# A change to a kernel

A Trainium2 kernel in Tile for eight cores. Each change is traced through the code before it is run; then its result is given, and at the end why.

## The inputs

From the reference program:

~~~python
D_MODEL = 2048
BATCH = 1
SEQ = 512
DEPTH = 1
GRID_W = 64
CTX_LEN = 256
MLA_HEADS = 8
MLA_NOPE = 128
MLA_ROPE = 64
MLA_QK_DIM = MLA_NOPE + MLA_ROPE
MLA_V = 128
MLA_Q_RANK = 512
MLA_KV_RANK = 256
NA_HEADS = 8
NA_HEAD_DIM = 128
NA_KH = 8
NA_KW = 16
MLA_OUT = MLA_HEADS * MLA_V
NA_WIDTH = NA_HEADS * NA_HEAD_DIM
MIX_WIDTH = MLA_OUT + NA_WIDTH
IN_MLA = MLA_Q_RANK + MLA_KV_RANK + MLA_ROPE
IN_WIDTH = IN_MLA + 3 * NA_WIDTH
N_EXPERTS = 16
EC_CAPACITY_FACTOR = 2
D_EXPERT = 1024
ROPE_THETA = 10000.0
EPS = 1e-6
Q_BLOCK = 128
N_MOD = 6
MLA_SCALE = MLA_QK_DIM ** -0.5
NA_SCALE = NA_HEAD_DIM ** -0.5
kernel_name = "hybrid_mla_natten_ec_moe_dit"
_drawn_inputs = setup_float32
def setup_float32(seed: int = 0) -> dict:
    key = jax.random.key(0)
    ks = jax.random.split(key, 32)
    f32 = jnp.float32
    D = D_MODEL
    def nrm(k, shape, scale):
        return jax.random.normal(k, shape, f32) * scale
    def gain(k, shape):
        return 1.0 + 0.02 * jax.random.normal(k, shape, f32)
    return {
        "x": nrm(ks[0], (BATCH, SEQ, D), 1.0),
        "c": nrm(ks[1], (BATCH, D), 1.0),
        "ctx": nrm(ks[2], (BATCH, CTX_LEN, D), 1.0),
        "c_ctx": nrm(ks[3], (D,), 1.0),
        "w_mod": nrm(ks[4], (DEPTH, D, N_MOD * D), 0.5 * D ** -0.5),
        "b_mod": nrm(ks[5], (DEPTH, N_MOD * D), 0.01),
        "g_norm1": gain(ks[6], (DEPTH, D)),
        "w_in": nrm(ks[7], (DEPTH, D, IN_WIDTH), D ** -0.5),
        "g_qa": gain(ks[8], (DEPTH, MLA_Q_RANK)),
        "w_qb": nrm(ks[9], (DEPTH, MLA_Q_RANK, MLA_HEADS * MLA_QK_DIM), MLA_Q_RANK ** -0.5),
        "g_kva": gain(ks[10], (DEPTH, MLA_KV_RANK)),
        "w_kvb": nrm(ks[11], (DEPTH, MLA_KV_RANK, MLA_HEADS * (MLA_NOPE + MLA_V)), MLA_KV_RANK ** -0.5),
        "g_q_mla": gain(ks[12], (DEPTH, MLA_QK_DIM)),
        "g_k_mla": gain(ks[13], (DEPTH, MLA_QK_DIM)),
        "g_q_na": gain(ks[14], (DEPTH, NA_HEAD_DIM)),
        "g_k_na": gain(ks[15], (DEPTH, NA_HEAD_DIM)),
        "rpb_na": nrm(ks[16], (DEPTH, NA_HEADS, 2 * NA_KH - 1, 2 * NA_KW - 1), 0.1),
        "g_out_mla": gain(ks[17], (DEPTH, MLA_OUT)),
        "g_out_na": gain(ks[18], (DEPTH, NA_WIDTH)),
        "w_out": nrm(ks[19], (DEPTH, MIX_WIDTH, D), MIX_WIDTH ** -0.5),
        "g_norm2": gain(ks[20], (DEPTH, D)),
        "w_router": nrm(ks[21], (DEPTH, D, N_EXPERTS), D ** -0.5),
        "w_gate": nrm(ks[22], (DEPTH, N_EXPERTS, D, D_EXPERT), D ** -0.5),
        "w_up": nrm(ks[23], (DEPTH, N_EXPERTS, D, D_EXPERT), D ** -0.5),
        "w_down": nrm(ks[24], (DEPTH, N_EXPERTS, D_EXPERT, D), D_EXPERT ** -0.5),
    }
def setup_float32(seed=0):
    import zlib
    import numpy as np
    out = dict(_drawn_inputs(seed))
    spreads = {}
    factors = {'b_mod': 3.359,
     'g_norm1': 8.0,
     'g_qa': 8.0,
     'g_kva': 8.0,
     'g_q_mla': 8.0,
     'g_k_mla': 8.0,
     'g_q_na': 8.0,
     'g_k_na': 8.0,
     'rpb_na': 8.0,
     'g_out_mla': 8.0,
     'g_out_na': 8.0,
     'g_norm2': 8.0}
    for name, (base, spread) in spreads.items():
        noise = np.random.default_rng([zlib.crc32(name.encode()), seed]).standard_normal(out[name].shape)
        drawn = base * np.exp(spread * noise) if base else spread * noise
        out[name] = __import__('jax').numpy.asarray(drawn.astype(out[name].dtype))
    for name, factor in factors.items():
        out[name] = (out[name] * factor).astype(out[name].dtype)
    return out
def setup_inputs():
    return {k: jnp.asarray(v).astype(jnp.bfloat16) for k, v in setup_float32(0).items()}
~~~

## The kernel

This version passes the check below. Parts that the changes do not touch are left out, as marked.

~~~python
import numpy as np
import ml_dtypes
import concourse.bass as bass
from concourse import mybir
BF = mybir.dt.bfloat16
H = mybir.dt.float16
F32 = mybir.dt.float32
A = mybir.AluOpType
AF = mybir.ActivationFunctionType
AX = mybir.AxisListType.X
EPS = 1e-6
ALL = ("core_a", "core_b", "hbm")
GRP = [list(range(8))]
def input_shard_spec():
    return {
        "w_qb": (None, None, ALL),
        "w_kvb": (None, None, ALL),
        "rpb_na": (None, ALL, None, None),
        "g_out_mla": (None, ALL),
        "g_out_na": (None, ALL),
        "w_out": (None, None, ALL),
        "g_norm2": (None, ALL),
# ... lines 23 to 26 left out
    }
def _tables():
    p = np.arange(128)
    inv = 10000.0 ** (-np.arange(16, dtype=np.float64) / 16)
# ... lines 31 to 35 left out
    ac = np.where(isrow, 0.0, c[None, :] * inv[f % 16][:, None])
    def ab(fn, sign):
        a = np.where(isrow, fn(ar) * sign, 0.0)
        b = np.where(isrow, 0.0, fn(ac) * sign)
        return np.concatenate([a, b], axis=1)
# ... lines 41 to 60 left out
    selm = np.zeros((8, 128, 2, 16), np.float32)
# ... lines 62 to 67 left out
class _Mem:
    SIZE = {BF: 2, H: 2, F32: 4}
    def __init__(self, pool, total):
        self.pool, self.holes, self.used = pool, [(0, total)], {}
    def alloc(self, shape, dt, name, top=False):
# ... lines 73 to 83 left out
        t = self.pool.tile(shape, dt, name=name, offset=off)
        self.used[t.tensor.name] = (off, off + n)
        return t
    def fits(self, n, spare=0):
        return any(b - a >= n for a, b in self.holes) and sum(b - a for a, b in self.holes) >= n + spare
    def free(self, *tiles):
        for t in tiles:
            self.holes.append(self.used.pop(t.tensor.name))
        self.holes.sort()
        out = []
        for a, b in self.holes:
            if out and out[-1][1] == a:
                out[-1] = (out[-1][0], b)
            else:
                out.append((a, b))
        self.holes = out
def kernel(tc, ins, outs):
    nc = tc.nc
    out = outs[0]
    rope_d, mask_d, selm_d = [nc.inline_tensor(a, name=n) for a, n in zip(_tables(), ("ropec", "maskc", "selmc"))]
# ... lines 104 to 106 left out
    with tc.sbuf_pool(name="all", bufs=1, reuse_waits="tile") as G, tc.tile_pool(name="dram", bufs=1, space=bass.MemoryType.DRAM) as DR, tc.psum_pool(name="ps", bufs=1) as PS:
        mem = _Mem(G, 206 * 1024)
        gt, free = mem.alloc, mem.free
        def b1(dt=F32, n=512):
            return PS.tile([128, n], dt, name="b1", tag="b1", bufs=4)
        def b2(n=1024):
            return PS.tile([128, n], F32, name="b2", tag="b2", bufs=2)
        def after(ins_, dep):
            tc.add_manual_dep(ins_.ins, dep.ins.name, sync_dep, reason="order of the loads")
            return ins_
        line = []
        def queue(d):
            if len(line) >= 3:
                after(d, line[-3])
            line.append(d)
            return d
# ... lines 123 to 126 left out
        every_om = gt([128, 8, 260], F32, "every_om")
        every_l = gt([128, 8, 84], F32, "every_l")
        every_r = gt([128, 8, 8], H, "every_r")
        xsT = gt([128, 8, 2, 128], H, "xsT")
        shared = [every_mod, *every_h, every_p, every_on, every_om, every_l, every_r, xsT]
        prmA = gt([128, 128], BF, "prmA")
        prmB = gt([128, 128], BF, "prmB")
        nc.vector.memset(prmA[:], 0.0)
        nc.vector.memset(prmB[:], 0.0)
        bm = ins["b_mod"]
        nc.scalar.dma_start(out=prmA[0:16, :], in_=ins["c"][0, :].rearrange("(a b) -> a b", b=128))
        nc.scalar.dma_start(out=prmA[16:32, :], in_=ins["c_ctx"][:].rearrange("(a b) -> a b", b=128))
        nc.scalar.dma_start(out=prmA[36:52, :], in_=ins["g_norm1"][0, :].rearrange("(a b) -> a b", b=128))
        xt = gt([96, 2048], BF, "xt")
        wm = [gt([128, 16, 256], BF, f"wm{ch}") for ch in range(2)]
        for ch in range(2):
            nc.sync.dma_start(out=prmA[32 + 2 * ch:34 + 2 * ch, :], in_=bm[0, bass.ds(pid * 256 + 2048 * ch, 256)].rearrange("(a b) -> a b", b=128))
        nc.sync.dma_start(out=xt[0:64, :], in_=x[0, bass.ds(pid * 64, 64), :])
        nc.sync.dma_start(out=xt[64:96, :], in_=ctx[0, bass.ds(pid * 32, 32), :])
        def load_mod(ch, t, k0, k1):
            return nc.sync.dma_start(out=t[:, k0:k1, :], in_=w_mod[0, 128 * k0:128 * k1, bass.ds(pid * 256 + 2048 * ch, 256)].rearrange("(k p) c -> p k c", p=128))
        for k in (0, 8):
            for ch in range(2):
                load_mod(ch, wm[ch], k, k + 8)
        wi = gt([128, 16, 512], BF, "wi")
        def load_wi(i):
            off = (0, 832, 832 + 1024, 832 + 2048)[i]
            return nc.sync.dma_start(out=wi[:, :, 128 * i:128 * i + 128], in_=w_in[0, :, bass.ds(pid * 128 + off, 128)].rearrange("(k p) c -> p k c", p=128))
        load_wi(0)
        nc.gpsimd.dma_start(out=prmB[16:20, :], in_=ins["g_qa"][0, :].rearrange("(a b) -> a b", b=128))
        nc.gpsimd.dma_start(out=prmB[20:22, :], in_=ins["g_kva"][0, :].rearrange("(a b) -> a b", b=128))
        for i, nm in ((0, "g_q_mla"), (1, "g_k_mla")):
            g = ins[nm]
            nc.gpsimd.dma_start(out=prmB[22 + i:23 + i, :], in_=g[:, 0:128])
            nc.gpsimd.dma_start(out=prmB[24 + i:25 + i, 0:64], in_=g[:, 128:192])
        for i, nm in enumerate(("g_q_na", "g_k_na")):
            nc.gpsimd.dma_start(out=prmB[26 + i:27 + i, :], in_=ins[nm][:, :])
        for i, nm in enumerate(("g_out_mla", "g_out_na")):
# ... lines 165 to 168 left out
        padd = DR.tile([15, 64], BF, name="padd")
# ... lines 170 to 172 left out
        flipb = gt([128, 128], BF, "flipb")
        idh = gt([128, 128], H, "idh")
        ddh = gt([128, 128], H, "ddh")
        ddt = gt([128, 2, 128], H, "ddt")
        idf = gt([128, 128], F32, "idf")
        ones_b = gt([128, 128], BF, "ones_b")
        cst = gt([128, 8], F32, "cst")
        iotaE = gt([128, 64, 16], H, "iotaE")
        thr = gt([128, 4, 512], BF, "thr")
# ... lines 182 to 192 left out
        nc.gpsimd.iota(idi[:], pattern=[[1, 128]], base=-127, channel_multiplier=1, allow_small_or_imprecise_dtypes=True)
        nc.vector.tensor_scalar(flipb[:], idi[:], 0.0, None, A.is_equal)
        nc.vector.memset(ones_b[:], 1.0)
        for i, v in enumerate((EPS, EPS * EPS, float(np.log(192.0 ** -0.5)), float(np.log(128.0 ** -0.5)), 0.0)):
            nc.vector.memset(cst[:, i:i + 1], v)
        eps_c, eps2_c, ls192, ls128, zero_c = (cst[:, i:i + 1] for i in range(5))
        nc.gpsimd.iota(tid[:].rearrange("p (b r c) -> p b r c", b=4, r=8), pattern=[[16, 4], [64, 8], [1, 16]], base=0, channel_multiplier=0, allow_small_or_imprecise_dtypes=True)
        nc.gpsimd.iota(iotaE[:], pattern=[[1, 64], [0, 16]], base=0, channel_multiplier=0, allow_small_or_imprecise_dtypes=True)
        for b in range(4):
            nc.vector.scalar_tensor_tensor(out=tdx[:, b], in0=tid[:, 128 * b:128 * b + 128], scalar=1.0, in1=idf[:], op0=A.mult, op1=A.mult, accum_out=tcol[:, b:b + 1])
            nc.vector.tensor_scalar(thr[:, b, :], tid[:], tcol[:, b:b + 1], -2e-38, A.is_lt, A.mult)
        free(tid, tdx, tcol)
        def rsq(o, i, scale, eps, lbias, tmp):
            nc.scalar.activation(tmp, i, AF.Ln, bias=eps, scale=scale)
            nc.scalar.activation(o, tmp, AF.Exp, bias=lbias, scale=-0.5)
        colA = gt([128, 128], F32, "colA")
        colB = gt([128, 128], F32, "colB")
        rows = gt([1, 6, 256], BF, "rows")
        ropec = gt([128, 216], F32, "ropec_s")
        maskt = gt([128, 1280], BF, "maskt")
        selm = gt([128, 2, 16], F32, "selm")
        x_own = gt([128, 4, 256], BF, "x_own")
        wr = gt([128, 2, 16], BF, "wr")
        gate1 = gt([128, 256], F32, "gate1")
        sh2 = gt([128, 256], F32, "sh2")
        a2 = gt([128, 256], F32, "a2")
        gate2 = gt([128, 256], F32, "gate2")
        qa_c, kva_c = colB[:, 16:20], colB[:, 20:22]
        gqn, gkn, gqr, gkr, gqna, gkna, gom, gon = (colB[:, i:i + 1] for i in range(22, 30))
        experts = []
        pend = [("w_gate", j, c) if i == 0 else ("w_up", j, c) for j in range(2) for c in range(4) for i in range(2)]
        pend += [("w_down", j, c) for c in range(4) for j in range(2)]
        loaded = {}
        def prefetch(n, spare=0):
            for _ in range(n):
                if not pend or not mem.fits(8192, spare):
                    return
                nm, j, c = pend.pop(0)
                t = gt([128, 16, 256], BF, f"e_{nm}{j}{c}", top=True)
                if nm == "w_down":
                    v = t[:].rearrange("p k f -> p (k f)").rearrange("p (k f) -> p k f", k=8)
                    src = ins[nm][0, j, :, 512 * c:512 * c + 512].rearrange("(k p) f -> p k f", p=128)
                else:
                    v, src = t[:], ins[nm][0, j, :, 256 * c:256 * c + 256].rearrange("(k p) f -> p k f", p=128)
                n_ = v.shape[1] // 2
                for h_ in range(2):
                    queue(nc.sync.dma_start(out=v[:, n_ * h_:n_ * h_ + n_, :], in_=src[:, n_ * h_:n_ * h_ + n_, :]))
                loaded[nm, j, c] = (t, v)
        with tc.collective(replica_groups=GRP, shared_outs=[t[:] for t in shared], sems=len(shared)) as cc:
            sems = {t.tensor.name: s for t, s in zip(shared, cc.sems)}
            def bcast(dst, src, **kw):
                s = sems[dst.tensor.name]
                cc.remote_dma_broadcast_einops(dst[:], src, remote_sem=s, **kw)
                trig = cc.last_trigger
                cc.wait_inc(s, 16, acquire=[dst[:]])
                return trig
            sc = gt([128, 32], H, "sc")
# ... lines 250 to 284 left out
            for q in range(4):
# ... lines 286 to 290 left out
                ks = slice(4 * q, 4 * q + 4)
                for l, (u, v) in enumerate(((0, 64), (64, 96))):
                    nc.vector.tensor_tensor(out=hf[:, ks, u:v], in0=tv[:, :, u:v], in1=a1[:, ks, l:l + 1].to_broadcast([128, 4, v - u]), op=A.mult)
                    nc.vector.tensor_tensor(out=hx[:, ks, u:v], in0=hf[:, ks, u:v], in1=sh1[:, ks, l:l + 1].to_broadcast([128, 4, v - u]), op=A.add)
                t_h.append(bcast(every_h[q], hx[:, ks, :], repeat="R p k f -> S p R k f"))
            free(xt, scr, hf, dg, hx, prmA, idi, ddt)
            queue(after(load_wi(2), t_h[3]))
            pt = b1(BF, 128)
            nc.tensor.transpose(pt[:], prmB[:], idb[:])
            nc.vector.tensor_copy(colB[:], pt[:])
            nc.vector.tensor_copy(colB[64:96, 24:26], colB[32:64, 24:26])
            nc.vector.tensor_copy(colB[96:128, 24:26], colB[0:32, 24:26])
            free(prmB)
            def hl(k):
                return every_h[k // 4][:, :, k % 4, 0:64].rearrange("p r (b c) -> p b r c", c=16)
            def hc(k):
                return every_h[k // 4][:, :, k % 4, 64:96]
            nc.sync.dma_start(out=ropec[:], in_=rope_d[:, :])
            nc.sync.dma_start(out=maskt[:], in_=mask_d[:, :])
            wq_s = gt([128, 4, 192], BF, "wq_s")
            wkv_s = gt([128, 2, 256], BF, "wkv_s")
            nc.sync.dma_start(out=wq_s[:], in_=ins["w_qb"][0].rearrange("(k p) c -> p k c", p=128))
            nc.sync.dma_start(out=wkv_s[:], in_=ins["w_kvb"][0].rearrange("(k p) c -> p k c", p=128))
            bias3 = gt([128, 8, 48], BF, "bias3")
            pa = padd[:]
            for r in range(8):
                src = bass.AP(tensor=pa.tensor, offset=pa.offset + r * 64, ap=[[1, 16], [64, 8], [1, 48]])
                nc.sync.dma_start(out=bias3[16 * r:16 * r + 16, :, :], in_=src)
            pp, pk, pq = b2(768), b2(768), b1()
            def proj(dst, w0, k, with_ctx):
                nc.tensor.matmul(dst[:, 0:512].rearrange("p (b r c) -> p b r c", b=4, r=8), wi[:, k, w0:w0 + 128], hl(k), start=k == 0, stop=k == 15)
                if with_ctx:
                    nc.tensor.matmul(dst[:, 512:768].rearrange("p (r c) -> p r c", r=8), wi[:, k, w0:w0 + 128], hc(k), start=k == 0, stop=k == 15)
            for q in range(4):
                for k in range(4 * q, 4 * q + 4):
                    proj(pp, 0, k, True)
            p_own = gt([128, 768], H, "p_own")
            nc.vector.tensor_copy(p_own[:, 0:512], pp[:, 0:512])
            nc.scalar.copy(p_own[:, 512:768], pp[:, 512:768])
            t_p = bcast(every_p, p_own[:], repeat="R p f -> S p R f")
            wq = gt([128, 4, 256], H, "wq")
# ... lines 332 to 357 left out
            free(wq_s, wkv_s, maskt, bias3, padt)
            def later_mod(chs):
                for ch in chs:
                    wm.append(gt([128, 16, 256], BF, f"wm{ch}"))
                    for k in (0, 8):
                        queue(after(load_mod(ch, wm[ch], k, k + 8), t_p))
# ... lines 364 to 451 left out
            nc.vector.tensor_tensor(out=km[:, 1, :], in0=kr[:], in1=rk_m[:], op=A.mult)
            rvp = b1(F32, 8)
            for t in range(6):
                for k in range(2):
                    nc.tensor.matmul(rvp[:, t:t + 1], skv[:, k, 128 * t:128 * t + 128], ones_b[:, 0:1], start=k == 0, stop=k == 1)
            rv = gt([128, 2, 8], F32, "rv")
            rsq(rv[:, 1, 0:6], rvp[:, 0:6], 1.0 / 256, eps_c, zero_c, rv[:, 0, 0:6])
            pvm = b2(768)
            for t in range(6):
                for k in range(2):
                    nc.tensor.matmul(pvm[:, 128 * t:128 * t + 128], evp[:, 4 + k, 128 * t:128 * t + 128], wkv[:, k, 128:256], start=k == 0, stop=k == 1)
            vm = gt([128, 6, 128], H, "vm")
            nc.vector.tensor_tensor(out=vm[:], in0=pvm[:].rearrange("p (t d) -> p t d", t=6), in1=rv[:, 1, 0:6].unsqueeze(2).to_broadcast([128, 6, 128]), op=A.mult)
            for k in range(16):
                proj(pq, 128, k, False)
            qn_f = gt([128, 512], F32, "qn_f")
            vn = gt([128, 6, 128], H, "vn")
            nc.scalar.copy(qn_f[:], pq[:])
            nc.scalar.activation(sq[:, 0, 0:512], qn_f[:], AF.Square)
            qnT = gt([128, 512], H, "qnT")
            knT = gt([128, 768], H, "knT")
            rq = gt([128, 512], F32, "rq")
            rk = gt([128, 768], F32, "rk")
            ssq = b1()
            nc.tensor.matmul(ssq[:], ones_b[:], sq[:, 0, 0:512], start=True, stop=True)
            ssk = b2(768)
            for (u, v) in halves:
                nc.tensor.matmul(ssk[:, u:v], ones_b[:], sq[:, 1, u:v], start=True, stop=True)
            rsq(rq[:], ssq[:], 1.0 / 128, eps_c, ls128, lnt[:, 0:512])
            rsq(rk[:], ssk[:], 1.0 / 128, eps_c, zero_c, lnt[:])
            nc.vector.scalar_tensor_tensor(out=qnT[:], in0=qn_f[:], scalar=gqna, in1=rq[:], op0=A.mult, op1=A.mult)
            nc.vector.scalar_tensor_tensor(out=knT[:], in0=kn_f[:], scalar=gkna, in1=rk[:], op0=A.mult, op1=A.mult)
            pv = b2(768)
            for k in range(16):
                proj(pv, 384, k, True)
            vnT = gt([128, 768], H, "vnT")
            nc.scalar.copy(vnT[:], pv[:])
            tpv = b1(H, 1024)
            for t in range(6):
                nc.tensor.transpose(tpv[:, 128 * t:128 * t + 128], vnT[:, 128 * t:128 * t + 128], idh[:])
            nc.vector.tensor_copy(vn[:].rearrange("p t d -> p (t d)"), tpv[:, 0:768])
            free(vnT)
            free(wi, every_p, sqp, skv, spe, rkv, zku, rk_m, sz, kk, tk1, tk2, tq, wq, wkv, szq, scq_s, rqm, qz, lnq, rv, *every_h)
            later_mod((4, 5))
            scb = gt([128, 16, 128], H, "scb")
            nc.gpsimd.tensor_copy(scb[:], sc[:, 0:16].unsqueeze(2).to_broadcast([128, 16, 128]))
            def mod_late(i, dst):
                pb = b1(F32, 256)
                nc.tensor.matmul(pb[:], ones_b[0:1, :], rows[:, i, :], start=True, stop=False)
                for k in range(16):
                    nc.tensor.matmul(pb[:], scb[:, k, :], wm[2 + i][:, k, :], start=False, stop=k == 15)
                if i == 2:
                    pg = b1(F32, 256)
                    nc.tensor.matmul(pg[:], ones_b[0:1, :], rows[:, 4, :], start=True, stop=True)
                    g2b = gt([128, 256], F32, "g2b")
                    nc.vector.tensor_copy(g2b[:], pg[:])
                    nc.vector.scalar_tensor_tensor(out=a2[:], in0=pb[:], scalar=1.0, in1=g2b[:], op0=A.add, op1=A.mult)
                    free(g2b)
                else:
                    nc.vector.tensor_copy(dst[:], pb[:])
            mod_late(0, gate1)
            mod_late(1, sh2)
            prefetch(30, 40000)
            st = gt([128, 8, 3], F32, "st")
            Pb = [gt([128, 768], H, f"P{i}") for i in range(3)]
            Pt = [gt([128, 768], H, f"Pt{i}") for i in range(3)]
            sob = gt([128, 512], BF, "so")
            turn = [0]
            def soft(i, S, P, n):
                nm, sm, ri = st[:, i, 0:1], st[:, i, 1:2], st[:, i, 2:3]
                nc.vector.tensor_reduce(out=nm, in_=S, axis=AX, op=A.max, negate=True)
                nc.scalar.activation(P[:, 0:n], S, AF.Exp, bias=nm, accum_out=sm)
                nc.vector.reciprocal(out=ri, in_=sm)
                nc.vector.tensor_scalar(P[:, 0:n], P[:, 0:n], ri, None, A.mult)
            def finish(oT, gcol, dstt, every):
                nc.scalar.activation(sob[:], oT[:], AF.Square)
                nc.vector.tensor_scalar(dstt[:, 0:256].bitcast(H), oT[:], gcol, None, A.mult)
                sp = b1(F32, 4)
                for b in range(4):
                    nc.tensor.matmul(sp[:, b:b + 1], sob[:, 128 * b:128 * b + 128], ones_b[:, 0:1], start=True, stop=True)
                nc.vector.tensor_copy(dstt[:, 256:260], sp[:])
                return bcast(every, dstt[:], repeat="R p f -> S p R f")
            def attend(i, S, l0, vals, oT, b):
                n = 768 - l0
                w = turn[0] % 3
                turn[0] += 1
                P, pts = Pb[w], Pt[w]
                soft(i, S[:, l0:768], P, n)
                nb = n // 128
                tp = b1(H, 1024)
                for j in range(nb):
                    nc.tensor.transpose(tp[:, 128 * j:128 * j + 128], P[:, 128 * j:128 * j + 128], idh[:])
                (nc.vector.tensor_copy if i % 2 else nc.scalar.copy)(pts[:, 0:n], tp[:, 0:n])
                for j in range(nb):
                    nc.tensor.matmul(oT[:, 128 * b:128 * b + 128], vals[j], pts[:, 128 * j:128 * j + 128], start=j == 0, stop=j == nb - 1)
# ... lines 547 to 550 left out
            for b in range(4):
                k0, k1 = max(b - 1, 0), min(b + 2, 4)
                n = (k1 - k0) * 128
                S = b2(768)
                l0 = 512 - n
                nc.tensor.matmul(S[:, l0:512], qnT[:, 128 * b:128 * b + 128], knT[:, 128 * k0:128 * k1], start=True, stop=False)
                nc.tensor.matmul(S[:, l0:512], flipb[:], nab[:, col:col + n], start=False, stop=True)
                nc.tensor.matmul(S[:, 512:768], qnT[:, 128 * b:128 * b + 128], knT[:, 512:768], start=True, stop=True)
                col += n
                attend(b, S, l0, [vn[:, kk_, :] for kk_ in list(range(k0, k1)) + [4, 5]], onT, b)
            t_on = finish(onT, gon, on_s, every_on)
            for b in range(4):
                S = b2(768)
                for (u, v) in halves:
                    for i in range(2):
                        nc.tensor.matmul(S[:, u:v], qm[:, i, 128 * b:128 * b + 128], km[:, i, u:v], start=i == 0, stop=i == 1)
                attend(4 + b, S, 0, [vm[:, j, :] for j in range(6)], omT, b)
            t_om = finish(omT, gom, om_s, every_om)
            mod_late(2, a2)
            mod_late(3, gate2)
            free(*wm[2:], scb, qnT, knT, vn, vm, qm, km, qn_f, kn_f, sq, rq, rk, lnt, nab, st, sob, *Pb, *Pt)
            prefetch(30, 34000)
            x1 = gt([128, 4, 256], F32, "x1")
            z = gt([128, 4, 256], H, "z")
            aff = gt([128, 4, 16], F32, "aff")
            rank16 = gt([128, 4, 16], H, "rank16")
            rs = gt([128, 3, 4], F32, "rs")
            rsl = gt([128, 2, 4], F32, "rsl")
            rab = gt([128, 2, 4], F32, "rab")
# ... lines 580 to 584 left out
            x1q = gt([128, 4, 256], BF, "x1q")
            nc.vector.tensor_copy(sh2h[:], sh2[:])
            tp2 = b1(H, 1024)
            for m in range(2):
                nc.tensor.transpose(tp2[:, 128 * m:128 * m + 128], sh2h[:, 128 * m:128 * m + 128], idh[:])
            nc.vector.tensor_copy(s2T[:].rearrange("p m t -> p (m t)"), tp2[:, 0:256])
            def inv(i, e):
                nc.vector.reduce_sum(out=rs[:, i, :], in_=e[:, :, 256:260].rearrange("p r b -> p b r"), axis=AX)
                rsq(rab[:, i, :], rs[:, i, :], 1.0 / 1024, eps_c, zero_c, rsl[:, i, :])
            def merge(i, e):
                res = []
                for b in range(4):
                    if b % 2 == 0:
                        p_ = b1()
                    o = p_[:, 256 * (b % 2):256 * (b % 2) + 256]
                    for k in range(8):
                        nc.tensor.matmul(o, e[:, k, 64 * b:64 * b + 64].bitcast(H), wo[:, 8 * i + k, :], start=k == 0, stop=k == 7)
                    res.append(o)
                return res
# ... lines 604 to 608 left out
            for b, pa in enumerate(merge(0, every_om)):
                nc.vector.scalar_tensor_tensor(out=x1[:, b, :], in0=pa, scalar=rab[:, 0, b:b + 1], in1=gate1[:], op0=A.mult, op1=A.mult)
                nc.vector.tensor_tensor(out=x1[:, b, :], in0=x1[:, b, :], in1=tmp[:, b, :], op=A.add)
                nc.vector.tensor_tensor(out=z[:, b, :], in0=x1[:, b, :], in1=a2[:], op=A.mult)
                nc.scalar.activation(x1q[:, b, :], x1[:, b, :], AF.Square, accum_out=lg[:, 64 + b:65 + b])
                tpz = b1(H, 1024)
                for m in range(2):
                    nc.tensor.transpose(tpz[:, 128 * m:128 * m + 128], z[:, b, 128 * m:128 * m + 128], idh[:])
                nc.scalar.copy(zT[:, :, 128 * b:128 * b + 128], tpz[:, 0:256].rearrange("p (m t) -> p m t", m=2))
            pl = b1(F32, 128)
            for b in range(4):
                for m in range(2):
                    nc.tensor.matmul(pl[:, 16 * b:16 * b + 16], zT[:, m, 128 * b:128 * b + 128], wr[:, m, :], start=m == 0, stop=m == 1)
            for m in range(2):
                nc.tensor.matmul(pl[:, 64:80], s2T[:, m, :], wr[:, m, :], start=m == 0, stop=m == 1)
            nc.vector.tensor_copy(lg[:, 0:64], pl[:, 0:64])
            nc.vector.tensor_copy(lg[:, 68:84], pl[:, 64:80])
            t_l = bcast(every_l, lg[:], repeat="R p f -> S p R f")
            free(wo, every_on, every_om, on_s, om_s, tmp, zT, s2T, sh2h, x1q)
            Pm = gt([128, 4, 64, 16], H, "Pm")
            Gm = gt([128, 8, 512], H, "Gm")
            h2 = gt([128, 4, 256], H, "h2")
            xo = gt([128, 2, 1024], H, "xo")
            prefetch(30, 21000)
            tot = gt([128, 84], F32, "tot")
            nc.vector.reduce_sum(out=tot[:], in_=every_l[:].rearrange("p r f -> p f r"), axis=AX)
            r2 = gt([128, 4], F32, "r2")
            rsq(r2[:], tot[:, 64:68], 1.0 / 2048, eps_c, zero_c, rs[:, 2, :])
            lo = gt([128, 4, 16], F32, "lo")
            mx = gt([128, 3, 4], F32, "mx")
            for b in range(4):
                nc.vector.scalar_tensor_tensor(out=lo[:, b, :], in0=tot[:, 16 * b:16 * b + 16], scalar=r2[:, b:b + 1], in1=tot[:, 68:84], op0=A.mult, op1=A.add)
            nc.vector.tensor_reduce(out=mx[:, 0, :], in_=lo[:], axis=AX, op=A.max)
            nc.vector.tensor_tensor(out=lo[:], in0=lo[:], in1=mx[:, 0, :].unsqueeze(2).to_broadcast([128, 4, 16]), op=A.subtract)
            nc.scalar.activation(lo[:], lo[:], AF.Exp)
            nc.vector.reduce_sum(out=mx[:, 1, :], in_=lo[:], axis=AX)
            nc.vector.reciprocal(out=mx[:, 2, :], in_=mx[:, 1, :])
            nc.vector.tensor_tensor(out=aff[:], in0=lo[:], in1=mx[:, 2, :].unsqueeze(2).to_broadcast([128, 4, 16]), op=A.mult)
            own = gt([128, 2, 4], F32, "own")
            ownt = gt([128, 2, 4, 16], F32, "ownt")
            rnk = gt([128, 4, 2], F32, "rnk")
            rnh = gt([128, 8], H, "rnh")
            junk = gt([128, 4, 512], BF, "junk")
            for j in range(2):
                nc.vector.tensor_tensor(out=ownt[:, j], in0=aff[:], in1=selm[:, j, :].unsqueeze(1).to_broadcast([128, 4, 16]), op=A.mult)
            nc.vector.reduce_sum(out=own[:], in_=ownt[:], axis=AX)
            for j in range(2):
                bc = b1()
                for b in range(4):
                    nc.tensor.matmul(bc[:, 128 * b:128 * b + 128], own[:, j, b:b + 1].to_broadcast([128, 128]), idf[:], start=True, stop=True)
                for b in range(4):
                    nc.vector.scalar_tensor_tensor(out=junk[:, b, :], in0=bc[:], scalar=own[:, j, b:b + 1], in1=thr[:, b, :], op0=A.subtract, op1=A.is_gt, accum_out=rnk[:, b, j:j + 1])
            nc.vector.tensor_copy(rnh[:], rnk[:].rearrange("p b j -> p (b j)"))
            t_r = bcast(every_r, rnh[:], repeat="R p f -> S p R f")
            nc.vector.tensor_copy(rank16[:].rearrange("p b (r j) -> p b r j", j=2), every_r[:].rearrange("p r (b j) -> p b r j", b=4))
            for b in range(4):
                nc.vector.scalar_tensor_tensor(out=h2[:, b, :], in0=z[:, b, :], scalar=r2[:, b:b + 1], in1=sh2[:], op0=A.mult, op1=A.add)
            for b in range(4):
                nc.vector.tensor_tensor(out=Pm[:, b], in0=iotaE[:], in1=rank16[:, b, :].unsqueeze(1).to_broadcast([128, 64, 16]), op=A.is_equal)
            for m in range(2):
                for n in range(2):
                    px = b1()
                    for b in range(4):
                        nc.tensor.matmul(px[:], h2[:, b, 128 * m:128 * m + 128], Pm[:, b].rearrange("p s e -> p (s e)")[:, 512 * n:512 * n + 512], start=b == 0, stop=b == 3)
                    (nc.scalar.copy if n else nc.vector.tensor_copy)(xo[:, m, :].rearrange("p (e s) -> p s e", e=16)[:, 32 * n:32 * n + 32, :], px[:].rearrange("p (s e) -> p s e", e=16))
            t_x = bcast(xsT, xo[:], rearrange="R p m (S f) -> S p R m f")
            Po = gt([128, 4, 2, 64], F32, "Po")
            for b in range(4):
                nc.vector.tensor_tensor(out=Po[:, b], in0=iotaE[:, :, 0].unsqueeze(1).to_broadcast([128, 2, 64]), in1=rnk[:, b, :].unsqueeze(2).to_broadcast([128, 2, 64]), op=A.is_equal)
            pgs = b1(F32, 2)
            for b in range(4):
                nc.tensor.matmul(pgs[:], Po[:, b].rearrange("p j s -> p (j s)"), own[:, :, b], start=b == 0, stop=b == 3)
            gsl = gt([128, 1], F32, "gsl")
            for j in range(2):
                nc.vector.tensor_copy(gsl[64 * j:64 * j + 64, :], pgs[64 * j:64 * j + 64, j:j + 1])
            free(tot, lo, mx, own, ownt, rnk, junk, h2, xo, Po, thr, z, sh2, a2, gate1, x_own, selm, wr, rows, every_l, iotaE, flipb, ddh)
        y_all = gt([128, 8, 256], BF, "y_all")
        allf = [gt([128, 8, 256], BF, f"allf{b}") for b in range(4)]
        act = gt([128, 2, 8, 64], BF, "act")
        ysb = gt([128, 2048], BF, "ysb")
        fin = gt([128, 4, 256], BF, "fin")
        sgs = [gt([128, 2, 64], F32, f"sg{i}") for i in range(2)]
        prefetch(30)
        xk = xsT[:].rearrange("p r m f -> p (r m) f")
        with tc.collective(replica_groups=GRP, shared_outs=[t[:] for t in (y_all, *allf)], sems=5) as cc:
            for r in range(8):
                pg = b1(H, 1024)
                for b in range(4):
                    for j in range(2):
                        nc.tensor.transpose(pg[64 * j:64 * j + 64, 128 * b:128 * b + 128], Pm[:, b, :, 2 * r + j], idh[:])
                (nc.scalar.copy if r % 2 else nc.vector.tensor_copy)(Gm[:, r, :], pg[:, 0:512])
            free(Pm)
            prefetch(30)
            for j in range(2):
                for c in range(4):
                    ps = b1(F32, 256)
                    pv4 = ps[:].rearrange("p (i t s) -> p i t s", i=2, t=2)
                    for i, nm in enumerate(("w_gate", "w_up")):
                        w, wv = loaded[nm, j, c]
                        for t in range(2):
                            for k in range(16):
                                nc.tensor.matmul(pv4[:, i, t, :], wv[:, k, 128 * t:128 * t + 128], xk[:, k, 64 * j:64 * j + 64], start=k == 0, stop=k == 15)
                    sg = sgs[c % 2]
                    nc.scalar.activation(sg[:], pv4[:, 0], AF.Silu)
                    nc.vector.tensor_tensor(out=act[:, j, 2 * c:2 * c + 2, :], in0=sg[:], in1=pv4[:, 1], op=A.mult)
                    free(loaded["w_gate", j, c][0], loaded["w_up", j, c][0])
                    prefetch(30)
            py = [b2(), b2()]
            for c in range(4):
                o = py[c // 2][:, 512 * (c % 2):512 * (c % 2) + 512]
                for k in range(8):
                    for j in range(2):
                        nc.tensor.matmul(o[64 * j:64 * j + 64, :], act[:, j, k, :], loaded["w_down", j, c][1][:, k, :], start=k == 0, stop=k == 7, skip_group_check=True)
                nc.vector.tensor_scalar(ysb[:, 512 * c:512 * c + 512], o, gsl[:], None, A.mult)
            cc.remote_dma_broadcast_einops(y_all[:], ysb[:], remote_sem=cc.sems[0], rearrange="R p (S f) -> S p R f")
            cc.wait_inc(cc.sems[0], 16, acquire=[y_all[:]])
            for b in range(4):
                po = b1(F32, 256)
                for r in range(8):
                    nc.tensor.matmul(po[:], Gm[:, r, 128 * b:128 * b + 128], y_all[:, r, :], start=r == 0, stop=r == 7)
                nc.vector.tensor_tensor(out=po[:], in0=po[:], in1=gate2[:], op=A.mult)
                nc.vector.tensor_tensor(out=fin[:, b, :], in0=po[:], in1=x1[:, b, :], op=A.add)
                cc.remote_dma_broadcast_einops(allf[b][:], fin[:, b, :], remote_sem=cc.sems[1 + b], repeat="R p f -> S p R f")
                cc.wait_inc(cc.sems[1 + b], 16, acquire=[allf[b][:]])
            for b in range(4):
                (nc.sync if b % 2 else nc.scalar).dma_start(out=out[0].rearrange("(r b c) d -> b r c d", r=8, b=4)[b], in_=allf[b][:].rearrange("p s f -> p (s f)"))
~~~

## The check

Each version is built for the chip and then run in the instruction-level simulator with its race detector on. The run must end, and the outputs must be finite and agree with the reference within bounds. A version can fail by a data race, a semaphore race, a deadlock, NaN or inf, wrong values, a read of memory that it has not written, or a refusal by the build. The simulator fills memory that was never written with NaN and refuses most reads of bytes that still belong to an earlier tile. Tile gives a tile its slot at its first write; tiles of one tag take their slots in the order in which the code first writes them, while other ready work may be reordered; a deadlock over slots is found when the kernel is built. The race detector takes semaphore waits and drains, with what follows from them, as order. Queue order serves between TensorE's matmuls and transposes, except in the row-tile case below; on another engine it does not order a compute instruction's write after an earlier compute instruction's read, whatever the distance. It also counts as data races, when nothing orders them, two engines on one PSUM bank and 32-partition quadrant, reads included; two matmuls from different row tiles of one tiling mode into one bank and quadrant; and two Pool instructions in which different Q7 cores both read or both write the same 16 partitions, the cores being counted from each operand's start partition. A wait on an engine's compute instruction covers its earlier compute instructions. Most reads of SBUF or PSUM bytes last written under another tensor's name are refused, padding included.

## Change 1, to the kernel above

~~~diff
--- before.py
+++ after.py
@@ -137,6 +137,14 @@
         nc.scalar.dma_start(out=prmA[0:16, :], in_=ins["c"][0, :].rearrange("(a b) -> a b", b=128))
         nc.scalar.dma_start(out=prmA[16:32, :], in_=ins["c_ctx"][:].rearrange("(a b) -> a b", b=128))
         nc.scalar.dma_start(out=prmA[36:52, :], in_=ins["g_norm1"][0, :].rearrange("(a b) -> a b", b=128))
+        wq_s = gt([128, 4, 192], BF, "wq_s")
+        wkv_s = gt([128, 2, 256], BF, "wkv_s")
+        ropec = gt([128, 216], F32, "ropec_s")
+        maskt = gt([128, 1280], BF, "maskt")
+        nc.scalar.dma_start(out=wq_s[:], in_=ins["w_qb"][0].rearrange("(k p) c -> p k c", p=128))
+        nc.scalar.dma_start(out=maskt[:], in_=mask_d[:, :])
+        nc.scalar.dma_start(out=wkv_s[:], in_=ins["w_kvb"][0].rearrange("(k p) c -> p k c", p=128))
+        nc.scalar.dma_start(out=ropec[:], in_=rope_d[:, :])
         xt = gt([96, 2048], BF, "xt")
         wm = [gt([128, 16, 256], BF, f"wm{ch}") for ch in range(2)]
         for ch in range(2):
@@ -208,8 +216,6 @@
         colA = gt([128, 128], F32, "colA")
         colB = gt([128, 128], F32, "colB")
         rows = gt([1, 6, 256], BF, "rows")
-        ropec = gt([128, 216], F32, "ropec_s")
-        maskt = gt([128, 1280], BF, "maskt")
         selm = gt([128, 2, 16], F32, "selm")
         x_own = gt([128, 4, 256], BF, "x_own")
         wr = gt([128, 2, 16], BF, "wr")
@@ -305,12 +311,6 @@
                 return every_h[k // 4][:, :, k % 4, 0:64].rearrange("p r (b c) -> p b r c", c=16)
             def hc(k):
                 return every_h[k // 4][:, :, k % 4, 64:96]
-            nc.sync.dma_start(out=ropec[:], in_=rope_d[:, :])
-            nc.sync.dma_start(out=maskt[:], in_=mask_d[:, :])
-            wq_s = gt([128, 4, 192], BF, "wq_s")
-            wkv_s = gt([128, 2, 256], BF, "wkv_s")
-            nc.sync.dma_start(out=wq_s[:], in_=ins["w_qb"][0].rearrange("(k p) c -> p k c", p=128))
-            nc.sync.dma_start(out=wkv_s[:], in_=ins["w_kvb"][0].rearrange("(k p) c -> p k c", p=128))
             bias3 = gt([128, 8, 48], BF, "bias3")
             pa = padd[:]
             for r in range(8):
@@ -464,9 +464,19 @@
             nc.vector.tensor_tensor(out=vm[:], in0=pvm[:].rearrange("p (t d) -> p t d", t=6), in1=rv[:, 1, 0:6].unsqueeze(2).to_broadcast([128, 6, 128]), op=A.mult)
             for k in range(16):
                 proj(pq, 128, k, False)
+            vn = gt([128, 6, 128], H, "vn")
             qn_f = gt([128, 512], F32, "qn_f")
-            vn = gt([128, 6, 128], H, "vn")
             nc.scalar.copy(qn_f[:], pq[:])
+            pv = b2(768)
+            for k in range(16):
+                proj(pv, 384, k, True)
+            vnT = gt([128, 768], H, "vnT")
+            nc.scalar.copy(vnT[:], pv[:])
+            tpv = b1(H, 1024)
+            for t in range(6):
+                nc.tensor.transpose(tpv[:, 128 * t:128 * t + 128], vnT[:, 128 * t:128 * t + 128], idh[:])
+            nc.vector.tensor_copy(vn[:].rearrange("p t d -> p (t d)"), tpv[:, 0:768])
+            free(vnT)
             nc.scalar.activation(sq[:, 0, 0:512], qn_f[:], AF.Square)
             qnT = gt([128, 512], H, "qnT")
             knT = gt([128, 768], H, "knT")
@@ -481,36 +491,30 @@
             rsq(rk[:], ssk[:], 1.0 / 128, eps_c, zero_c, lnt[:])
             nc.vector.scalar_tensor_tensor(out=qnT[:], in0=qn_f[:], scalar=gqna, in1=rq[:], op0=A.mult, op1=A.mult)
             nc.vector.scalar_tensor_tensor(out=knT[:], in0=kn_f[:], scalar=gkna, in1=rk[:], op0=A.mult, op1=A.mult)
-            pv = b2(768)
-            for k in range(16):
-                proj(pv, 384, k, True)
-            vnT = gt([128, 768], H, "vnT")
-            nc.scalar.copy(vnT[:], pv[:])
-            tpv = b1(H, 1024)
-            for t in range(6):
-                nc.tensor.transpose(tpv[:, 128 * t:128 * t + 128], vnT[:, 128 * t:128 * t + 128], idh[:])
-            nc.vector.tensor_copy(vn[:].rearrange("p t d -> p (t d)"), tpv[:, 0:768])
-            free(vnT)
             free(wi, every_p, sqp, skv, spe, rkv, zku, rk_m, sz, kk, tk1, tk2, tq, wq, wkv, szq, scq_s, rqm, qz, lnq, rv, *every_h)
             later_mod((4, 5))
-            scb = gt([128, 16, 128], H, "scb")
-            nc.gpsimd.tensor_copy(scb[:], sc[:, 0:16].unsqueeze(2).to_broadcast([128, 16, 128]))
-            def mod_late(i, dst):
+            scb = gt([128, 16, 64], H, "scb")
+            nc.gpsimd.tensor_copy(scb[:], sc[:, 0:16].unsqueeze(2).to_broadcast([128, 16, 64]))
+            def mod_late(pair, dsts):
                 pb = b1(F32, 256)
-                nc.tensor.matmul(pb[:], ones_b[0:1, :], rows[:, i, :], start=True, stop=False)
+                for h_, i in enumerate(pair):
+                    nc.tensor.matmul(pb[64 * h_:64 * h_ + 64, :], ones_b[0:1, 0:64], rows[:, i, :], start=True, stop=False, skip_group_check=True)
                 for k in range(16):
-                    nc.tensor.matmul(pb[:], scb[:, k, :], wm[2 + i][:, k, :], start=False, stop=k == 15)
-                if i == 2:
-                    pg = b1(F32, 256)
-                    nc.tensor.matmul(pg[:], ones_b[0:1, :], rows[:, 4, :], start=True, stop=True)
-                    g2b = gt([128, 256], F32, "g2b")
-                    nc.vector.tensor_copy(g2b[:], pg[:])
-                    nc.vector.scalar_tensor_tensor(out=a2[:], in0=pb[:], scalar=1.0, in1=g2b[:], op0=A.add, op1=A.mult)
-                    free(g2b)
-                else:
-                    nc.vector.tensor_copy(dst[:], pb[:])
-            mod_late(0, gate1)
-            mod_late(1, sh2)
+                    for h_, i in enumerate(pair):
+                        nc.tensor.matmul(pb[64 * h_:64 * h_ + 64, :], scb[:, k, :], wm[2 + i][:, k, :], start=False, stop=k == 15, skip_group_check=True)
+                for h_, (i, dst) in enumerate(zip(pair, dsts)):
+                    src = pb[64 * h_:64 * h_ + 64, :]
+                    if i == 2:
+                        pg = b1(F32, 256)
+                        nc.tensor.matmul(pg[:], ones_b[0:1, :], rows[:, 4, :], start=True, stop=True)
+                        g2b = gt([128, 256], F32, "g2b")
+                        nc.vector.tensor_copy(g2b[:], pg[:])
+                        for o in range(2):
+                            nc.vector.scalar_tensor_tensor(out=dst[64 * o:64 * o + 64, :], in0=src, scalar=1.0, in1=g2b[64 * h_:64 * h_ + 64, :], op0=A.add, op1=A.mult)
+                        free(g2b)
+                    else:
+                        nc.vector.tensor_copy(dst[0:64, :], src)
+                        nc.scalar.copy(dst[64:128, :], src)
             prefetch(30, 40000)
             st = gt([128, 8, 3], F32, "st")
             Pb = [gt([128, 768], H, f"P{i}") for i in range(3)]
@@ -566,8 +570,8 @@
                         nc.tensor.matmul(S[:, u:v], qm[:, i, 128 * b:128 * b + 128], km[:, i, u:v], start=i == 0, stop=i == 1)
                 attend(4 + b, S, 0, [vm[:, j, :] for j in range(6)], omT, b)
             t_om = finish(omT, gom, om_s, every_om)
-            mod_late(2, a2)
-            mod_late(3, gate2)
+            mod_late((0, 2), (gate1, a2))
+            mod_late((1, 3), (sh2, gate2))
             free(*wm[2:], scb, qnT, knT, vn, vm, qm, km, qn_f, kn_f, sq, rq, rk, lnt, nab, st, sob, *Pb, *Pt)
             prefetch(30, 34000)
             x1 = gt([128, 4, 256], F32, "x1")
@@ -626,10 +630,9 @@
             t_l = bcast(every_l, lg[:], repeat="R p f -> S p R f")
             free(wo, every_on, every_om, on_s, om_s, tmp, zT, s2T, sh2h, x1q)
             Pm = gt([128, 4, 64, 16], H, "Pm")
-            Gm = gt([128, 8, 512], H, "Gm")
             h2 = gt([128, 4, 256], H, "h2")
             xo = gt([128, 2, 1024], H, "xo")
-            prefetch(30, 21000)
+            prefetch(30, 9000)
             tot = gt([128, 84], F32, "tot")
             nc.vector.reduce_sum(out=tot[:], in_=every_l[:].rearrange("p r f -> p f r"), axis=AX)
             r2 = gt([128, 4], F32, "r2")
@@ -662,7 +665,7 @@
             t_r = bcast(every_r, rnh[:], repeat="R p f -> S p R f")
             nc.vector.tensor_copy(rank16[:].rearrange("p b (r j) -> p b r j", j=2), every_r[:].rearrange("p r (b j) -> p b r j", b=4))
             for b in range(4):
-                nc.vector.scalar_tensor_tensor(out=h2[:, b, :], in0=z[:, b, :], scalar=r2[:, b:b + 1], in1=sh2[:], op0=A.mult, op1=A.add)
+                nc.gpsimd.scalar_tensor_tensor(out=h2[:, b, :], in0=z[:, b, :], scalar=r2[:, b:b + 1], in1=sh2[:], op0=A.mult, op1=A.add)
             for b in range(4):
                 nc.vector.tensor_tensor(out=Pm[:, b], in0=iotaE[:], in1=rank16[:, b, :].unsqueeze(1).to_broadcast([128, 64, 16]), op=A.is_equal)
             for m in range(2):
@@ -682,37 +685,39 @@
             for j in range(2):
                 nc.vector.tensor_copy(gsl[64 * j:64 * j + 64, :], pgs[64 * j:64 * j + 64, j:j + 1])
             free(tot, lo, mx, own, ownt, rnk, junk, h2, xo, Po, thr, z, sh2, a2, gate1, x_own, selm, wr, rows, every_l, iotaE, flipb, ddh)
+        Gm = gt([128, 8, 512], H, "Gm")
         y_all = gt([128, 8, 256], BF, "y_all")
-        allf = [gt([128, 8, 256], BF, f"allf{b}") for b in range(4)]
         act = gt([128, 2, 8, 64], BF, "act")
         ysb = gt([128, 2048], BF, "ysb")
         fin = gt([128, 4, 256], BF, "fin")
         sgs = [gt([128, 2, 64], F32, f"sg{i}") for i in range(2)]
         prefetch(30)
         xk = xsT[:].rearrange("p r m f -> p (r m) f")
+        for r in range(8):
+            pg = b1(H, 1024)
+            for b in range(4):
+                for j in range(2):
+                    nc.tensor.transpose(pg[64 * j:64 * j + 64, 128 * b:128 * b + 128], Pm[:, b, :, 2 * r + j], idh[:])
+            (nc.scalar.copy if r % 2 else nc.vector.tensor_copy)(Gm[:, r, :], pg[:, 0:512])
+        free(Pm)
+        prefetch(30)
+        for j in range(2):
+            for c in range(4):
+                ps = b1(F32, 256)
+                pv4 = ps[:].rearrange("p (i t s) -> p i t s", i=2, t=2)
+                for i, nm in enumerate(("w_gate", "w_up")):
+                    w, wv = loaded[nm, j, c]
+                    for t in range(2):
+                        for k in range(16):
+                            nc.tensor.matmul(pv4[:, i, t, :], wv[:, k, 128 * t:128 * t + 128], xk[:, k, 64 * j:64 * j + 64], start=k == 0, stop=k == 15)
+                sg = sgs[c % 2]
+                nc.scalar.activation(sg[:], pv4[:, 0], AF.Silu)
+                nc.vector.tensor_tensor(out=act[:, j, 2 * c:2 * c + 2, :], in0=sg[:], in1=pv4[:, 1], op=A.mult)
+                free(loaded["w_gate", j, c][0], loaded["w_up", j, c][0])
+                prefetch(30, 18000)
+        allf = [gt([128, 8, 256], BF, f"allf{b}") for b in range(4)]
+        prefetch(30)
         with tc.collective(replica_groups=GRP, shared_outs=[t[:] for t in (y_all, *allf)], sems=5) as cc:
-            for r in range(8):
-                pg = b1(H, 1024)
-                for b in range(4):
-                    for j in range(2):
-                        nc.tensor.transpose(pg[64 * j:64 * j + 64, 128 * b:128 * b + 128], Pm[:, b, :, 2 * r + j], idh[:])
-                (nc.scalar.copy if r % 2 else nc.vector.tensor_copy)(Gm[:, r, :], pg[:, 0:512])
-            free(Pm)
-            prefetch(30)
-            for j in range(2):
-                for c in range(4):
-                    ps = b1(F32, 256)
-                    pv4 = ps[:].rearrange("p (i t s) -> p i t s", i=2, t=2)
-                    for i, nm in enumerate(("w_gate", "w_up")):
-                        w, wv = loaded[nm, j, c]
-                        for t in range(2):
-                            for k in range(16):
-                                nc.tensor.matmul(pv4[:, i, t, :], wv[:, k, 128 * t:128 * t + 128], xk[:, k, 64 * j:64 * j + 64], start=k == 0, stop=k == 15)
-                    sg = sgs[c % 2]
-                    nc.scalar.activation(sg[:], pv4[:, 0], AF.Silu)
-                    nc.vector.tensor_tensor(out=act[:, j, 2 * c:2 * c + 2, :], in0=sg[:], in1=pv4[:, 1], op=A.mult)
-                    free(loaded["w_gate", j, c][0], loaded["w_up", j, c][0])
-                    prefetch(30)
             py = [b2(), b2()]
             for c in range(4):
                 o = py[c // 2][:, 512 * (c % 2):512 * (c % 2) + 512]
~~~

### Trace

1. Hunks in order.
 - `wq_s`, `wkv_s`, `ropec`, `maskt` are allocated and loaded early, from `nc.scalar` instead of `nc.sync`; their later declarations and loads are removed.
 - `vn` is allocated before `qn_f`. The `pv` projection, `vnT`, the `tpv` transposes and `free(vnT)` move ahead of the `Square`, `ssq` and `ssk` work (tags b1 and b2).
 - `scb` shrinks to [128,16,64]. `mod_late` takes a pair of rows and fills the two 64-partition halves of one b1 bank.
 - All four modulation rows are computed after `t_om`, where two were computed before attention.
 - `Gm` leaves the first collective, and the spare of its prefetch goes from 21000 to 9000.
 - `h2` moves from `nc.vector` to `nc.gpsimd`.
 - The `Pm` transposes and expert gate/up loop run before the second collective opens. `allf` is allocated after that loop, which prefetches with a spare of 18000.

2. Early loads. Who writes `wq_s` before its first read? `nc.scalar.dma_start(out=wq_s[:], ...)` does, under the same name that `free(wq_s, wkv_s, maskt, bias3, padt)` later uses. The sources are kernel inputs and inline tensors, which nothing in the kernel writes. They are plain copies without cast (BF to BF, F32 to F32), which the Trainium skill on DMA allows from the ACT queue. Tile attaches the completion waits to readers, so the issuing engine does not matter to them. `wq_s` (1536 B) and `wkv_s` (1024 B) are live 2560 B per partition earlier; `ropec` and `maskt` only change position. The start-up total has left-out terms and cannot be formed.

3. The `pv` block. Is the data still alive? `proj(pv, 384, k, True)` reads `wi` and `every_h`, both freed only in the later `free(wi, every_p, ..., *every_h)`. First writes in b2 now run `pvm`, `pv`, `ssk`, with two slots. `pv` takes a slot that an earlier tile has left, and `ssk` waits for the reads of `pvm`, by the product into `vm`, which depends on nothing later. In b1 the order is `rvp`, `pq`, `tpv`, `ssq`: four slots, and `pq` is drained by `nc.scalar.copy(qn_f[:], pq[:])`. No cycle of slots follows.

4. `vnT` is [128,768] H. The transposes write 6 × 128 fp16 = 1536 B, inside one 2 KiB bank, and `vn` receives all 768 columns from `tpv[:, 0:768]`. `free(vnT)` comes after them, and `qnT` landing on those bytes waits for the transposes. `sq[:, 0, 0:512]` is still written before `ssq` reads it.

5. `mod_late((0, 2), (gate1, a2))`. First trip, h_ = 0: `pb[0:64]` gets the bias row with start=True; h_ = 1: `pb[64:128]` does the same. Does the second start wipe the first? The Trainium skill on PSUM states that a start clears the bank only on the quadrants written: 0 and 1 for h_ = 0, 2 and 3 for h_ = 1. The groups are disjoint. For k = 0, 7 and 15, each half adds `scb[:, k, :]` (K = 128, M = 64) times `wm[2]` or `wm[4]`; at k = 15 both stop. For `(1, 3)` the weights are `wm[3]` and `wm[5]`. All the stationary columns are equal, so 64 columns give the same value on each row.

6. Tiling conflicts in that bank? The halves are column tiles of the same rows. The bias matmul has K = 1 at partition 0; the others have K = 128 starting at partition 0. No two distinct row tiles of one mode share a quadrant. Output starts 0 and 64 with M = 64 are proper column positions.

7. Evacuation. `nc.vector.tensor_copy(dst[0:64, :], src)` and `nc.scalar.copy(dst[64:128, :], src)` read one bank from two engines. Tile serialises same-bank access by two engines, so no collision stands. For (1, 3) the second source is `pb[64:128]`, and rows 0 to 127 of `gate2` are written in full. For `a2`, both trips take `in0=src` at partition 64 and `in1=g2b[64:128]`, also at 64; the output starts at 0, then at 64. Only one input is in PSUM, so the two-SBUF-quadrant hazard has no instance. Shifting between partition blocks on output is the form of `colB[64:96, 24:26]` from `colB[32:64, 24:26]`.

8. Does anything read `gate1` or `sh2` before the new place? Among the printed lines `sh2h` copies `sh2` after it, and `x1`, `z` and `h2` come later still. Lines 547 to 550 and 580 to 584 are left out. `scb` and `wm[2:]` stay live until the `free` after the calls. `pb` and `pg` need two b1 slots while the attention outputs are already drained by `finish`.

9. `h2` on Pool. Operands: `z` (SBUF fp16), `r2[:, b:b+1]` (SBUF fp32 pointer), `sh2` (SBUF fp32), output SBUF fp16. None is in PSUM. The Trainium skill does not list this opcode for Pool, so acceptance by the builder is not proved. Every operand starts at partition 0 over 128, so each core stays with its own 16 partitions across the four instructions, and outputs for b = 0 to 3 are disjoint columns. `px` matmuls read `h2` through a Tile wait; `free(..., h2, ..., z, sh2)` follows.

10. Space after `prefetch(30, 9000)`. Later allocations: tot 336, r2 16, lo 256, mx 48, own 32, ownt 512, rnk 32, rnh 16, junk 4096, Po 2048, gsl 4: 7396 B. With small rounding this stays under 9000. A contiguous hole for `junk` (4096 B) depends on `alloc`, which is left out.

11. After the large `free`, `Gm` 8192, `y_all` 4096, `act` 2048, `ysb` 4096, `fin` 2048 and `sgs` 1024 need 21504 B, against 29696 B for the old set at that place (with `allf`, without `Gm`). The list released there includes junk 4096, thr 4096, xo 4096, rows 3072, every_l 2688 and eight 1–2 KiB tiles, above 21504 B in total. Contiguity again rests on `alloc`.

12. Could a weight be missing from `loaded`? The unspared `prefetch(30)` calls fill the space before the loop. Each trip frees 16384 B; the spare rule needs 26192 B of holes, so the first trip may load none, and afterwards two per trip follow. The deficit stays at a few tiles. After c = 3, j = 1, `allf` takes 4 × 4096 = 16384 B, under the 18000 kept, and `prefetch(30)` loads the remaining `w_down`, for which 128 KiB of gate/up tiles have been released.

13. Second collective. Do the remote writes to `y_all` and `allf` hit old readers on a peer? Both are in `shared_outs`, opened after their allocation, with reuse waits on the freed bytes. All cores run the same allocations. The sends keep separate `cc.sems[0]` and `cc.sems[1 + b]`, each with its own `wait_inc` of 16. `Gm` and `act` are local and written before use. The broadcasts of the first collective finish through their own waits before `xk` is read.

14. No certain fault emerges. The riskiest new access is the pair of groups in one `pb` bank, closed by the start argument of step 5: `pb[64 * h_:64 * h_ + 64, :]` keeps the groups in different quadrants. The residual doubt is a build refusal, over the Pool opcode or a fragmented allocation. The forecast is that the version passes.

Verdict before the run: it passes the check (chance of passing: 77 in 100).

### Result

The version was refused by the build.

~~~text
ValueError: I-1230: Engine Pool is invalid for TensorScalarPtr instruction. Must be DVE. A scalar_tensor_tensor runs only on the Vector engine (DVE), and the compiler refuses the program. Use nc.vector.scalar_tensor_tensor
~~~

## Trying a fix

Step 9 left open whether Pool takes this opcode. I-1230 refuses it: `nc.gpsimd.scalar_tensor_tensor` into `h2[:, b, :]` becomes TensorScalarPtr, which must be DVE. The repair must supply a Vector engine here; Pool `tensor_tensor` pairs would round the product separately. No other printed line has this slip.

~~~diff
--- before.py
+++ after.py
@@ -666,5 +666,5 @@
             nc.vector.tensor_copy(rank16[:].rearrange("p b (r j) -> p b r j", j=2), every_r[:].rearrange("p r (b j) -> p b r j", b=4))
             for b in range(4):
-                nc.gpsimd.scalar_tensor_tensor(out=h2[:, b, :], in0=z[:, b, :], scalar=r2[:, b:b + 1], in1=sh2[:], op0=A.mult, op1=A.add)
+                nc.vector.scalar_tensor_tensor(out=h2[:, b, :], in0=z[:, b, :], scalar=r2[:, b:b + 1], in1=sh2[:], op0=A.mult, op1=A.add)
             for b in range(4):
                 nc.vector.tensor_tensor(out=Pm[:, b], in0=iotaE[:], in1=rank16[:, b, :].unsqueeze(1).to_broadcast([128, 64, 16]), op=A.is_equal)
~~~

The four `h2` instructions are again the form that the passing kernel uses, so I-1230 cannot recur and no space or slot is added. The refusal may have hidden a later fault: `Gm` needs 8192 contiguous bytes after the large `free`, and `allf` needs four holes of 4096 bytes. The paired `pb` halves lie in different quadrants and should hold. Fragmentation, which rests on left-out lines of `alloc`, is the main remaining risk. Chance of passing: 80 in 100.

The patched version passed the check.

The run confirms that I-1230 came from the `h2` line and that nothing behind it fails; the patched version was not run on a chip. The patch cures the fault but gives up `h2` on Pool. The try's "must supply a Vector engine" is too strong for the arithmetic: separate rounding is a weak reason against a Pool `tensor_tensor` pair, since an fp32 tile keeps the product from fp16 rounding. The other hunks passed together, so none is proven alone.

## Why change 1 failed

The deciding rule comes from the message: a `scalar_tensor_tensor` runs only on the Vector engine, whatever memories and partitions its operands use. Before the change the same arithmetic was protected by being issued on `nc.vector`.

The build refuses this version, so no program exists and nothing reaches a chip.

The trace in hindsight. Step 9 reached the right instruction and left it open: "acceptance by the builder is not proved". Its checks of memories, start partitions and waits were sound but could not settle whether Pool has the instruction. Step 14 then listed "a build refusal, over the Pool opcode" as residual doubt and ranked the `pb` groups as the riskiest access.

The forecast of a pass still took it as likely that operands legal for Pool make the operation legal there, and that was false. The printed code gave a warning: every other printed `scalar_tensor_tensor`, for `tdx`, `lo`, `junk`, `x1`, `qnT`, `knT` and `a2`, is on `nc.vector`, while the kernel's printed Pool compute is only `iota` and `tensor_copy`. That pattern does not prove the rule, but it made this the riskiest new line.

The byte totals in steps 10 and 11, 7396, 21504 and 29696, recount correctly. Step 12's "afterwards two per trip follow" need not hold. If less than 1616 B of holes was left before the loop, the second trip loads only one tile: the 32768 B freed by then, less 8192 B and plus that remainder, is under 26192 B. That did not decide the result. The patched version keeps the other hunks, and its run showed no second fault.

To carry over. When a change moves an instruction to Pool, check that the engine accepts that instruction, separately from its operands' memories and partitions. A `scalar_tensor_tensor` is refused there even where all its operands are in SBUF and start at partition 0.
